# A change to a kernel

A Trainium2 kernel in Tile. Each change is traced through the code before it is run; then its result is given, and at the end why.

## The inputs

From the reference program:

~~~python
D_MODEL = 1024
BATCH = 1
SEQ = 512
DEPTH = 2
D_MIX = D_MODEL
LRU_WIDTH = D_MIX // 2
LRU_BLOCKS = 8
LRU_BLOCK = LRU_WIDTH // LRU_BLOCKS
LRU_CONV = 4
LRU_C = 8.0
RET_HEADS = 4
RET_WIDTH = D_MIX // 4
RET_HEAD_DIM = RET_WIDTH // RET_HEADS
RET_CHUNK = 128
ROPE_BASE = 10000.0
HG_HEADS = 4
HG_WIDTH = D_MIX // 4
HG_HEAD_DIM = HG_WIDTH // HG_HEADS
HG_CHUNK = 64
IN_SPLITS = [LRU_WIDTH, LRU_WIDTH] + [RET_WIDTH] * 4 + [HG_WIDTH] * 4
IN_COLS = sum(IN_SPLITS)
D_FF = ((8 * D_MODEL // 3 + 255) // 256) * 256
FFN_CONV = 3
NORM_EPS = 1e-6
kernel_name = "hymba_style_rglru_retention_hgrn2_convffn"
_drawn_inputs = setup_inputs
def setup_inputs(seed: int = 0) -> dict:
    key = jax.random.key(seed)
    ks = jax.random.split(key, 24)
    f32 = jnp.float32
    nrm = lambda k, shape, s: jax.random.normal(k, shape, f32) * s
    u = jax.random.uniform(ks[9], (DEPTH, LRU_WIDTH), f32, 0.9, 0.999)
    a0 = u ** (1.0 / LRU_C)
    lam = jnp.log(a0) - jnp.log1p(-a0)
    return {
        "x": nrm(ks[0], (BATCH, SEQ, D_MODEL), 1.0),
        "norm1_w": 1.0 + nrm(ks[1], (DEPTH, D_MODEL), 0.02),
        "w_in": nrm(ks[2], (DEPTH, D_MODEL, IN_COLS), D_MODEL ** -0.5),
        "lru_conv_w": nrm(ks[3], (DEPTH, LRU_CONV, LRU_WIDTH), LRU_CONV ** -0.5),
        "lru_conv_b": nrm(ks[4], (DEPTH, LRU_WIDTH), 0.01),
        "lru_wa": nrm(ks[5], (DEPTH, LRU_BLOCKS, LRU_BLOCK, LRU_BLOCK), LRU_BLOCK ** -0.5),
        "lru_ba": nrm(ks[6], (DEPTH, LRU_WIDTH), 0.01),
        "lru_wx": nrm(ks[7], (DEPTH, LRU_BLOCKS, LRU_BLOCK, LRU_BLOCK), LRU_BLOCK ** -0.5),
        "lru_bx": nrm(ks[8], (DEPTH, LRU_WIDTH), 0.01),
        "lru_lambda": lam,
        "ret_norm_w": 1.0 + nrm(ks[10], (DEPTH, RET_WIDTH), 0.02),
        "hg_lower_bounds": nrm(ks[11], (DEPTH, HG_WIDTH), 0.5),
        "hg_norm_w": 1.0 + nrm(ks[12], (DEPTH, HG_WIDTH), 0.02),
        "w_out": nrm(ks[13], (DEPTH, D_MIX, D_MODEL), D_MIX ** -0.5),
        "norm2_w": 1.0 + nrm(ks[14], (DEPTH, D_MODEL), 0.02),
        "ffn_w_up": nrm(ks[15], (DEPTH, D_MODEL, 2 * D_FF), D_MODEL ** -0.5),
        "ffn_conv_w": nrm(ks[16], (DEPTH, FFN_CONV, 2 * D_FF), FFN_CONV ** -0.5),
        "ffn_conv_b": nrm(ks[17], (DEPTH, 2 * D_FF), 0.01),
        "ffn_w_down": nrm(ks[18], (DEPTH, D_FF, D_MODEL), D_FF ** -0.5),
        "final_norm_w": 1.0 + nrm(ks[19], (D_MODEL,), 0.02),
    }
def setup_inputs(seed=0):
    import zlib
    import numpy as np
    out = dict(_drawn_inputs(seed))
    spreads = {}
    factors = {'lru_ba': 64.0,
     'lru_bx': 64.0,
     'ret_norm_w': 6.514,
     'hg_lower_bounds': 2.922,
     'hg_norm_w': 6.799,
     'norm2_w': 2.776,
     'ffn_conv_b': 5.553,
     'final_norm_w': 8.037,
     'lru_conv_b': 4.355}
    for name, (base, spread) in spreads.items():
        noise = np.random.default_rng([zlib.crc32(name.encode()), seed]).standard_normal(out[name].shape)
        drawn = base * np.exp(spread * noise) if base else spread * noise
        out[name] = __import__('jax').numpy.asarray(drawn.astype(out[name].dtype))
    for name, factor in factors.items():
        out[name] = (out[name] * factor).astype(out[name].dtype)
    return out
~~~

## The kernel

This version passes the check below.

~~~python
from contextlib import ExitStack
import concourse.bass as bass
import concourse.tile as tile
from concourse import mybir
from concourse._compat import with_exitstack
F32 = mybir.dt.float32
F32R = mybir.dt.float32r
U8 = mybir.dt.uint8
AF = mybir.ActivationFunctionType
ALU = mybir.AluOpType
PSUM = bass.MemoryType.PSUM
S = 512
D = 1024
DEPTH = 2
KD = D // 128
NC = S // 128
NU = 22
GROUPS = [6, 6, 5, 5]
LEVELS = [1, 2, 4, 8, 16, 32, 64]
EPS = 1e-6
PCOLS = {}
_o = 0
for _n, _w in (
    ("n1", 8), ("n2", 8), ("lcw", 16), ("lcb", 4), ("lba", 4), ("lbx", 4), ("lam", 4),
    ("rnw", 2), ("hnw", 2), ("lb", 2), ("fcw", 132), ("fcb", 44),
):
    PCOLS[_n] = _o
    _o += _w
PL = _o
CCOLS = {}
_o = 0
for _n, _w in (
    ("ident", 128), ("tri", 128), ("kdec", 16), ("hind", 2), ("hmean", 2), ("dmean", 1), ("eps", 1),
    ("cos", S), ("sin", S), ("G0", S), ("G1", S), ("mask", 448),
):
    CCOLS[_n] = (_o, _w)
    _o += _w
CW = _o
CSMALL = CCOLS["cos"][0]
WIN = (
    [("f", 2304), ("f", 2048), ("v", 2560, 0), ("v", 2560, 1), ("f", 2432), ("f", 2176)]
    + [("f", 1024), ("f", 1280), ("v", 1536, 0), ("v", 1536, 1), ("f", 1152), ("f", 1408)]
    + [("f", 128 * j) for j in range(4)]
    + [("f", 1792), ("f", 1920), ("f", 2816), ("f", 2944)]
    + [("f", 512 + 128 * j) for j in range(4)]
)
@with_exitstack
def kernel_body(ctx, tc, x_in, win, wout, wup, wdn, lruw, params, consts, out):
    nc = tc.nc
    V, A, G, T = nc.vector, nc.scalar, nc.gpsimd, nc.tensor
    const = ctx.enter_context(tc.tile_pool(name="const", bufs=1))
    xpool = ctx.enter_context(tc.tile_pool(name="xp", bufs=1))
    xwpool = ctx.enter_context(tc.tile_pool(name="xwp", bufs=1))
    rpool = ctx.enter_context(tc.tile_pool(name="rp", bufs=1))
    rawp = ctx.enter_context(tc.tile_pool(name="raw", bufs=3))
    wp = ctx.enter_context(tc.tile_pool(name="wp", bufs=4))
    mm_ps = ctx.enter_context(tc.tile_pool(name="mm", bufs=5, space=PSUM))
    sm_ps = ctx.enter_context(tc.tile_pool(name="sm", bufs=3, space=PSUM))
    prm = const.tile([128, DEPTH * PL + 8], F32, name="prm")
    nc.scalar.dma_start(out=prm, in_=params)
    x = []
    for k in range(KD):
        t = xpool.tile([128, S], F32, name=f"x{k}")
        nc.scalar.dma_start(out=t, in_=x_in[:, k, :])
        x.append(t)
    csm = const.tile([128, CSMALL], F32, name="csm")
    nc.scalar.dma_start(out=csm, in_=consts[:, 0:CSMALL])
    msk = const.tile([128, len(LEVELS), 64], U8, name="msk")
    mskf = rpool.tile([128, len(LEVELS) * 64], F32, name="sq")
    nc.scalar.dma_start(out=mskf, in_=consts[:, CW - len(LEVELS) * 64:CW])
    V.tensor_copy(out=msk.rearrange("p i r -> p (i r)"), in_=mskf)
    cbig = const.tile([128, 4 * S], F32, name="cbig")
    nc.scalar.dma_start(out=cbig, in_=consts[:, CSMALL:CSMALL + 4 * S])
    def cc(name):
        o, w = CCOLS[name]
        return csm[:, o:o + w] if o < CSMALL else cbig[:, o - CSMALL:o - CSMALL + w]
    ident, tri, kdec = cc("ident"), cc("tri"), cc("kdec")
    hind, hmean, dmean, eps = cc("hind"), cc("hmean"), cc("dmean"), cc("eps")
    gtab = [cc("G0"), cc("G1")]
    def pc(l, name, j=0, n=1):
        o = l * PL + PCOLS[name] + j
        return prm[:, o:o + n]
    def load_w(src):
        w = src.shape[1]
        raw = rawp.tile([128, 1024], F32, name="raw")
        nc.sync.dma_start(out=raw[:, :w], in_=src)
        wh = wp.tile([128, 1024], F32R, name="wh")
        wl = wp.tile([128, 1024], F32R, name="wl")
        A.activation(out=wh[:, :w], in_=raw[:, :w], func=AF.Copy)
        V.tensor_tensor(out=wl[:, :w], in0=raw[:, :w], in1=wh[:, :w].bitcast(F32), op=ALU.subtract)
        return wh, wl
    def mm3(ps, ah, al, bh, bl, start, stop):
        T.matmul(out=ps, lhsT=ah, rhs=bh, start=start, stop=False)
        T.matmul(out=ps, lhsT=ah, rhs=bl, start=False, stop=False)
        T.matmul(out=ps, lhsT=al, rhs=bh, start=False, stop=stop)
    def rsqrt_cols(pool, ps, shape, name):
        sd = pool.tile(shape, F32, name=f"{name}_sd")
        A.activation(out=sd, in_=ps, func=AF.Sqrt, bias=eps)
        rc = pool.tile(shape, F32, name=f"{name}_rc")
        V.reciprocal(out=rc, in_=sd)
        t = pool.tile(shape, F32, name=f"{name}_nt")
        V.tensor_tensor(out=t, in0=rc, in1=rc, op=ALU.mult)
        V.scalar_tensor_tensor(out=t, in0=ps, scalar=EPS, in1=t, op0=ALU.add, op1=ALU.mult)
        V.tensor_scalar(out=t, in0=t, scalar1=-0.5, scalar2=1.5, op0=ALU.mult, op1=ALU.add)
        V.tensor_tensor(out=rc, in0=rc, in1=t, op=ALU.mult)
        return rc
    def rms_cols(ssq, name):
        ps = sm_ps.tile([128, NC], F32, name=f"{name}_ps", tag="sm")
        for c in range(NC):
            T.matmul(out=ps[:, c:c + 1], lhsT=ssq[:, c * 128:(c + 1) * 128], rhs=dmean)
        rc = rsqrt_cols(rpool, ps, [128, NC], "rms")
        rps = sm_ps.tile([128, S], F32, name=f"{name}_rps", tag="sm")
        for c in range(NC):
            T.matmul(out=rps[:, c * 128:(c + 1) * 128], lhsT=rc[:, c:c + 1].to_broadcast([128, 128]), rhs=ident)
        rb = rpool.tile([128, S], F32, name="rb")
        A.activation(out=rb, in_=rps, func=AF.Copy)
        return rc, rb
    def norm(nw, name):
        xh, xl = [], []
        ssq = rpool.tile([128, S], F32, name="ssq")
        for k in range(KD):
            h = xwpool.tile([128, S], F32R, name=f"xh{k}")
            lo = xwpool.tile([128, S], F32R, name=f"xl{k}")
            A.activation(out=h, in_=x[k], func=AF.Copy, scale=nw(k))
            V.scalar_tensor_tensor(out=lo, in0=x[k], scalar=nw(k), in1=h.bitcast(F32),
                                   op0=ALU.mult, op1=ALU.subtract)
            xh.append(h)
            xl.append(lo)
            add_sq(ssq, k)
        rc, rb = rms_cols(ssq, name)
        return xh, xl, rc, rb
    def add_sq(ssq, k):
        if k == 0:
            A.activation(out=ssq, in_=x[0], func=AF.Square)
        else:
            sq = rpool.tile([128, S], F32, name="sq")
            A.activation(out=sq, in_=x[k], func=AF.Square)
            G.tensor_tensor(out=ssq, in0=ssq, in1=sq, op=ALU.add)
    lamc = const.tile([128, DEPTH, 4, 3], F32, name="lamc")
    lbc = const.tile([128, DEPTH, 2, 2], F32, name="lbc")
    def setup_small():
        tp = rpool
        for l in range(DEPTH):
            lam = pc(l, "lam", 0, 4)
            ab = tp.tile([128, 4], F32, name="sp_ab")
            V.tensor_scalar(out=ab, in0=lam, scalar1=-1.0, scalar2=None, op0=ALU.mult)
            rl = tp.tile([128, 4], F32, name="sp_rl")
            V.tensor_scalar(out=rl, in0=ab, scalar1=0.0, scalar2=None, op0=ALU.max)
            V.tensor_tensor(out=ab, in0=ab, in1=lam, op=ALU.max)
            e = tp.tile([128, 4], F32, name="sp_e")
            A.activation(out=e, in_=ab, func=AF.Exp, scale=-1.0)
            z = tp.tile([128, 4], F32, name="sp_z")
            V.tensor_scalar(out=z, in0=e, scalar1=2.0, scalar2=None, op0=ALU.add)
            V.reciprocal(out=z, in_=z)
            V.tensor_tensor(out=z, in0=z, in1=e, op=ALU.mult)
            z2 = tp.tile([128, 4], F32, name="sp_z2")
            V.tensor_tensor(out=z2, in0=z, in1=z, op=ALU.mult)
            s = tp.tile([128, 4], F32, name="sp_s")
            V.tensor_scalar(out=s, in0=z2, scalar1=1.0 / 17.0, scalar2=1.0 / 15.0, op0=ALU.mult, op1=ALU.add)
            for d in (13, 11, 9, 7, 5, 3, 1):
                V.tensor_tensor(out=s, in0=s, in1=z2, op=ALU.mult)
                V.tensor_scalar(out=s, in0=s, scalar1=1.0 / d, scalar2=None, op0=ALU.add)
            V.tensor_tensor(out=s, in0=s, in1=z, op=ALU.mult)
            V.scalar_tensor_tensor(out=s, in0=s, scalar=2.0, in1=rl, op0=ALU.mult, op1=ALU.add)
            for i, f in enumerate((-8.0, -16.0, 8.0)):
                V.tensor_scalar(out=lamc[:, l, :, i], in0=s, scalar1=f, scalar2=None, op0=ALU.mult)
        p0, p1 = pc(0, "lb", 0, 2), pc(1, "lb", 0, 2)
        mx = tp.tile([128, 2], F32, name="sm_m")
        V.tensor_tensor(out=mx, in0=p0, in1=p1, op=ALU.max)
        ex = tp.tile([128, 2, 2], F32, name="sm_e")
        V.tensor_tensor(out=ex[:, 0, :], in0=p0, in1=mx, op=ALU.subtract)
        V.tensor_tensor(out=ex[:, 1, :], in0=p1, in1=mx, op=ALU.subtract)
        A.activation(out=ex, in_=ex, func=AF.Exp)
        V.tensor_tensor(out=mx, in0=ex[:, 0, :], in1=ex[:, 1, :], op=ALU.add)
        V.reciprocal(out=mx, in_=mx)
        for l in range(DEPTH):
            V.tensor_tensor(out=ex[:, l, :], in0=ex[:, l, :], in1=mx, op=ALU.mult)
        V.tensor_tensor(out=ex[:, 1, :], in0=ex[:, 0, :], in1=ex[:, 1, :], op=ALU.add)
        for l in (1, 0):
            V.tensor_tensor(out=lbc[:, l, :, 0], in0=ex[:, l, :], in1=ex[:, 0, :], op=ALU.subtract)
            V.tensor_scalar(out=lbc[:, l, :, 1], in0=lbc[:, l, :, 0], scalar1=-1.0, scalar2=1.0,
                            op0=ALU.mult, op1=ALU.add)
    def mixers(l, xh, xl, rc, rb):
        ms = ExitStack()
        mp = ms.enter_context(tc.tile_pool(name=f"mix{l}", bufs=2, reuse_waits="tile"))
        wsrc = iter(range(len(WIN)))
        lw = mp.tile([128, 2, 4, 128], F32, name="lw", bufs=1)
        nc.sync.dma_start(out=lw, in_=lruw[l])
        def proj():
            wh, wl = load_w(win[l, next(wsrc)])
            ps = mm_ps.tile([128, S], F32, name="pps", tag="mm")
            for k in range(KD):
                sl = slice(k * 128, (k + 1) * 128)
                mm3(ps, wh[:, sl], wl[:, sl], xh[k], xl[k], k == 0, k == KD - 1)
            return ps
        def evac(name, **kw):
            ps = proj()
            t = mp.tile([128, S], F32, name=name, **kw)
            V.tensor_tensor(out=t, in0=ps, in1=rb, op=ALU.mult)
            return t
        def proj_v(name):
            ws = [load_w(win[l, next(wsrc)]) for _ in range(2)]
            v = mp.tile([128, NC, 256], F32, name=name, bufs=1)
            for c in range(NC):
                ps = mm_ps.tile([128, 256], F32, name="vps", tag="mm")
                ts = slice(c * 128, (c + 1) * 128)
                for k in range(KD):
                    wh, wl = ws[k // 4]
                    sl = slice((k % 4) * 256, (k % 4 + 1) * 256)
                    mm3(ps, xh[k][:, ts], xl[k][:, ts], wh[:, sl], wl[:, sl], k == 0, k == KD - 1)
                A.activation(out=v[:, c, :], in_=ps, func=AF.Copy, scale=rc[:, c:c + 1])
            return v
        def head_norm(src, name):
            sq = mp.tile([128, S], F32, name="sq", bufs=1)
            A.activation(out=sq, in_=src, func=AF.Square)
            ps = sm_ps.tile([128, NC, 2], F32, name=f"{name}_ps", tag="sm")
            for c in range(NC):
                T.matmul(out=ps[:, c, :], lhsT=sq[:, c * 128:(c + 1) * 128], rhs=hmean)
            hc = rsqrt_cols(mp, ps, [128, NC, 2], "hn")
            rps = sm_ps.tile([128, S], F32, name=f"{name}_rps", tag="sm")
            for c in range(NC):
                for h in range(2):
                    T.matmul(out=rps[64 * h:64 * h + 64, c * 128:(c + 1) * 128],
                             lhsT=hc[:, c, h:h + 1].to_broadcast([128, 64]), rhs=ident, skip_group_check=True)
            return rps
        def split_y(pool, src, name):
            h = pool.tile([128, S], F32R, name=f"{name}h", bufs=1)
            lo = pool.tile([128, S], F32R, name=f"{name}l", bufs=1)
            A.activation(out=h, in_=src, func=AF.Copy)
            V.tensor_tensor(out=lo, in0=src, in1=h.bitcast(F32), op=ALU.subtract)
            return h, lo
        def gated(on, nw, name):
            g = evac("ev", bufs=3)
            A.activation(out=g, in_=g, func=AF.Silu)
            V.scalar_tensor_tensor(out=g, in0=on, scalar=nw, in1=g, op0=ALU.mult, op1=ALU.mult)
            return split_y(mp, g, name)
        hp = ExitStack()
        hpool = hp.enter_context(tc.tile_pool(name=f"hg{l}", bufs=1, reuse_waits="tile"))
        def level(kt, qp, st, i, s):
            nb = 64 // s
            pl = sm_ps.tile([128, NC, 2, 64], F32, name="hg_pl", tag="sm")
            for c in range(NC):
                rhs = qp[:, :, c * 128:(c + 1) * 128].rearrange("p h (b t s) -> p h b t s", t=2, s=s)[:, :, :, 1, :]
                T.matmul(out=pl[:, c].rearrange("p h (b s) -> p h b s", s=s),
                         lhsT=kt[:, c * 128:(c + 1) * 128], rhs=rhs)
            V.copy_predicated(
                out=st.rearrange("p g (b t s) -> p g b t s", t=2, s=s)[:, :, :, 1, :],
                mask=msk[:, i, :].rearrange("p (b s) -> p b s", s=s).unsqueeze(1).to_broadcast([128, NC * 2, nb, s]),
                data=pl.rearrange("p c h (b s) -> p (c h) b s", s=s),
            )
        def extend(kt, qp, p, s):
            nb = S // (2 * s)
            pv = p[:, 0:2 * nb].rearrange("p (b t) -> p b t", t=2)
            kl = kt.rearrange("p (b t s) -> p b t s", t=2, s=s)[:, :, 0, :]
            G.tensor_tensor(out=kl, in0=kl, in1=pv[:, :, 1:2].to_broadcast([128, nb, s]), op=ALU.mult)
            qr = qp.rearrange("p h (b t s) -> p h b t s", t=2, s=s)[:, :, :, 1, :]
            V.tensor_tensor(out=qr, in0=qr,
                            in1=pv[:, :, 0].unsqueeze(1).unsqueeze(3).to_broadcast([128, 2, nb, s]), op=ALU.mult)
            p2 = hpool.tile([128, S // 2], F32, name="hg_p", bufs=2)
            V.tensor_tensor(out=p2[:, 0:nb], in0=pv[:, :, 0], in1=pv[:, :, 1], op=ALU.mult)
            return p2
        hv = None
        hon = []
        for ft in range(2):
            fp = evac("ev", bufs=3)
            f = hpool.tile([128, S], F32, name="hg_f", bufs=2)
            kt = hpool.tile([128, S], F32, name="hg_k", bufs=2)
            lb, olb = lbc[:, l, ft, 0:1], lbc[:, l, ft, 1:2]
            A.activation(out=f, in_=fp, func=AF.Sigmoid)
            A.activation(out=kt, in_=fp, func=AF.Sigmoid, scale=-1.0)
            V.tensor_scalar(out=f, in0=f, scalar1=olb, scalar2=lb, op0=ALU.mult, op1=ALU.add)
            V.tensor_scalar(out=kt, in0=kt, scalar1=olb, scalar2=None, op0=ALU.mult)
            q = evac("ev", bufs=3)
            A.activation(out=q, in_=q, func=AF.Silu)
            qk = mp.tile([128, S], F32, name="sq", bufs=1)
            G.tensor_tensor(out=qk, in0=q, in1=kt, op=ALU.mult)
            qp = hpool.tile([128, 2, S], F32, name="hg_qp")
            G.memset(qp, 0.0)
            for h in range(2):
                hs = slice(64 * h, 64 * h + 64)
                V.tensor_tensor(out=qp[hs, h, :], in0=q[hs, :], in1=f[hs, :], op=ALU.mult)
            dps = sm_ps.tile([128, NC, 2], F32, name="hg_dps", tag="sm")
            for c in range(NC):
                T.matmul(out=dps[:, c, :], lhsT=qk[:, c * 128:(c + 1) * 128], rhs=hind)
            st = hpool.tile([128, NC * 2, 128], F32, name="hg_st")
            V.tensor_tensor(out=st, in0=dps.rearrange("p c h -> p (c h)").unsqueeze(2).to_broadcast([128, NC * 2, 128]),
                            in1=ident.unsqueeze(1).to_broadcast([128, NC * 2, 128]), op=ALU.mult)
            if hv is None:
                hv = proj_v("hg_v")
            p = f
            for i, s in enumerate(LEVELS):
                level(kt, qp, st, i, s)
                p = extend(kt, qp, p, s)
            ps = sm_ps.tile([128, 2, 2, 128], F32, name="hg_p128", tag="sm")
            for j in range(2):
                c = 2 * j
                T.matmul(out=ps[:, j], lhsT=kt[:, c * 128:(c + 1) * 128], rhs=qp[:, :, (c + 1) * 128:(c + 2) * 128])
            s128 = hpool.tile([128, 2, 2, 128], F32, name="hg_s128")
            A.activation(out=s128, in_=ps, func=AF.Copy)
            p = extend(kt, qp, p, 128)
            s256 = []
            for m in range(2):
                ps = sm_ps.tile([128, 2, 256], F32, name="hg_p256", tag="sm")
                T.matmul(out=ps, lhsT=kt[:, m * 128:(m + 1) * 128], rhs=qp[:, :, 256:512])
                t = hpool.tile([128, 2, 256], F32, name=f"hg_s256_{m}")
                A.activation(out=t, in_=ps, func=AF.Copy)
                s256.append(t)
            ops = sm_ps.tile([128, S], F32, name="hg_o", tag="sm")
            def pv(c, n0, n1, sc, start):
                for h in range(2):
                    d0 = (2 * ft + h) * 64
                    T.matmul(out=ops[64 * h:64 * h + 64, n0:n1], lhsT=hv[:, c, d0:d0 + 64], rhs=sc(h),
                             start=start, stop=False, skip_group_check=True)
            pv(0, 256, 512, lambda h: s256[0][:, h, :], True)
            pv(1, 256, 512, lambda h: s256[1][:, h, :], False)
            pv(0, 128, 256, lambda h: s128[:, 0, h, :], False)
            pv(2, 384, 512, lambda h: s128[:, 1, h, :], False)
            for c in range(NC):
                pv(c, c * 128, (c + 1) * 128, lambda h: st[:, 2 * c + h, :], False)
            o = mp.tile([128, S], F32, name="hg_on")
            A.activation(out=o, in_=ops, func=AF.Copy)
            rps = head_norm(o, "hgn")
            V.tensor_tensor(out=o, in0=o, in1=rps, op=ALU.mult)
            hon.append(o)
        hp.close()
        lp = ExitStack()
        lpool = lp.enter_context(tc.tile_pool(name=f"lr{l}", bufs=1, reuse_waits="tile"))
        def rope(name):
            a = evac("ev", bufs=3)
            sw = mp.tile([128, S], F32, name="rp_s", bufs=1)
            for b in range(4):
                src = (b ^ 1) * 32
                nc.sync.dma_start(out=sw[b * 32:(b + 1) * 32, :], in_=a[src:src + 32, :])
            r = mp.tile([128, S], F32, name=name)
            V.tensor_tensor(out=r, in0=a, in1=cc("cos"), op=ALU.mult)
            G.tensor_tensor(out=sw, in0=sw, in1=cc("sin"), op=ALU.mult)
            V.tensor_tensor(out=r, in0=r, in1=sw, op=ALU.add)
            return r
        rv = None
        ron = []
        for ft in range(2):
            rq = rope("rq")
            rk = rope("rk")
            if rv is None:
                rv = proj_v("rv")
            ops = sm_ps.tile([128, S], F32, name="rt_o", tag="sm")
            for m in range(NC):
                n = S - 128 * m
                sts = []
                for h in range(2):
                    hd = 2 * ft + h
                    hs = slice(64 * h, 64 * h + 64)
                    ps = sm_ps.tile([128, S], F32, name="rt_ps", tag="sm")
                    T.matmul(out=ps[:, :n], lhsT=rk[hs, m * 128:(m + 1) * 128], rhs=rq[hs, m * 128:S])
                    st = mp.tile([128, S], F32, name="rt_st", bufs=3)
                    kd = kdec[:, hd * NC + m:hd * NC + m + 1]
                    V.scalar_tensor_tensor(out=st[:, 0:128], in0=ps[:, 0:128], scalar=kd, in1=tri,
                                           op0=ALU.mult, op1=ALU.mult)
                    if n > 128:
                        A.activation(out=st[:, 128:n], in_=ps[:, 128:n], func=AF.Copy, scale=kd)
                    sts.append(st)
                for h in range(2):
                    d0 = (2 * ft + h) * 64
                    T.matmul(out=ops[64 * h:64 * h + 64, m * 128:S], lhsT=rv[:, m, d0:d0 + 64], rhs=sts[h][:, :n],
                             start=m == 0, stop=False, skip_group_check=True)
            o = mp.tile([128, S], F32, name="rt_on")
            V.tensor_tensor(out=o, in0=ops, in1=gtab[ft], op=ALU.mult)
            rps = head_norm(o, "rtn")
            V.tensor_tensor(out=o, in0=o, in1=rps, op=ALU.mult)
            ron.append(o)
        hl = []
        for j in range(4):
            xr = evac("ev", bufs=3)
            xc = lpool.tile([128, S], F32, name="lr_xc")
            A.activation(out=xc, in_=xr, func=AF.Identity, scale=pc(l, "lcw", 3 * 4 + j), bias=pc(l, "lcb", j))
            for d in (1, 2, 3):
                V.scalar_tensor_tensor(out=xc[:, d:], in0=xr[:, :S - d], scalar=pc(l, "lcw", (3 - d) * 4 + j),
                                       in1=xc[:, d:], op0=ALU.mult, op1=ALU.add)
            gates = []
            for w, b in ((0, "lba"), (1, "lbx")):
                ps = sm_ps.tile([128, S], F32, name="lr_ps", tag="sm")
                T.matmul(out=ps, lhsT=lw[:, w, j, :], rhs=xc)
                g = lpool.tile([128, S], F32, name=f"lr_g{w}")
                A.activation(out=g, in_=ps, func=AF.Sigmoid, bias=pc(l, b, j))
                gates.append(g)
            r, ig = gates
            G.tensor_tensor(out=ig, in0=ig, in1=xc, op=ALU.mult)
            a = lpool.tile([128, S], F32, name="lr_a")
            a2 = lpool.tile([128, S], F32, name="lr_a2")
            A.activation(out=a, in_=r, func=AF.Exp, scale=lamc[:, l, j, 0:1])
            A.activation(out=a2, in_=r, func=AF.Exp, scale=lamc[:, l, j, 1:2])
            A.activation(out=r, in_=r, func=AF.Tanh, scale=lamc[:, l, j, 2:3])
            V.scalar_tensor_tensor(out=a2, in0=a2, scalar=1.0, in1=r, op0=ALU.add, op1=ALU.mult)
            A.activation(out=a2, in_=a2, func=AF.Sqrt)
            G.tensor_tensor(out=a2, in0=a2, in1=ig, op=ALU.mult)
            h = mp.tile([128, S], F32, name="lr_h", bufs=4)
            V.tensor_tensor_scan(out=h, data0=a, data1=a2, initial=0.0, op0=ALU.mult, op1=ALU.add)
            hl.append(h)
        yr = [gated(ron[ft], pc(l, "rnw", ft), f"yr{ft}") for ft in range(2)]
        yh = [gated(hon[ft], pc(l, "hnw", ft), f"yh{ft}") for ft in range(2)]
        yl = []
        for j in range(4):
            g = evac("ev", bufs=3)
            A.activation(out=g, in_=g, func=AF.Gelu_apprx_tanh)
            V.tensor_tensor(out=g, in0=g, in1=hl[j], op=ALU.mult)
            yl.append(split_y(lpool, g, f"yl{j}"))
        y = yl + yr + yh
        order = [4, 5, 6, 7, 0, 1, 2, 3]
        for m in range(KD):
            wh, wl = load_w(wout[l, m])
            ps = mm_ps.tile([128, S], F32, name="ops", tag="mm")
            for i, k in enumerate(order):
                sl = slice(k * 128, (k + 1) * 128)
                mm3(ps, wh[:, sl], wl[:, sl], y[k][0], y[k][1], i == 0, i == KD - 1)
            V.tensor_tensor(out=x[m], in0=x[m], in1=ps, op=ALU.add)
        lp.close()
        ms.close()
    def ffn(l, xh, xl, rb):
        fs = ExitStack()
        fp = fs.enter_context(tc.tile_pool(name=f"ffn{l}", bufs=2, reuse_waits="tile"))
        starts = [sum(GROUPS[:i]) for i in range(len(GROUPS))]
        g_t = {}
        def conv_up(t, name):
            wh, wl = load_w(wup[l, t])
            ps = mm_ps.tile([128, S], F32, name="ups", tag="mm")
            for k in range(KD):
                sl = slice(k * 128, (k + 1) * 128)
                mm3(ps, wh[:, sl], wl[:, sl], xh[k], xl[k], k == 0, k == KD - 1)
            hs = fp.tile([128, S], F32, name="hs")
            V.tensor_tensor(out=hs, in0=ps, in1=rb, op=ALU.mult)
            cv = fp.tile([128, S], F32, name=name)
            A.activation(out=cv, in_=hs, func=AF.Identity, scale=pc(l, "fcw", 88 + t), bias=pc(l, "fcb", t))
            for d in (1, 2):
                V.scalar_tensor_tensor(out=cv[:, d:], in0=hs[:, :S - d], scalar=pc(l, "fcw", (2 - d) * 44 + t),
                                       in1=cv[:, d:], op0=ALU.mult, op1=ALU.add)
            return cv
        def up(gi):
            for t in range(starts[gi], starts[gi] + GROUPS[gi]):
                ga = conv_up(t, "cg")
                A.activation(out=ga, in_=ga, func=AF.Silu)
                va = conv_up(t + NU, "cvv")
                V.tensor_tensor(out=va, in0=ga, in1=va, op=ALU.mult)
                h = fp.tile([128, S], F32R, name="gh", bufs=12)
                lo = fp.tile([128, S], F32R, name="gl", bufs=12)
                A.activation(out=h, in_=va, func=AF.Copy)
                V.tensor_tensor(out=lo, in0=va, in1=h.bitcast(F32), op=ALU.subtract)
                g_t[t] = (h, lo)
        def down(gi):
            n = GROUPS[gi]
            base = starts[gi] * 1024
            for m in range(KD):
                wh, wl = load_w(wdn[l, :, base + m * n * 128:base + (m + 1) * n * 128])
                ps = mm_ps.tile([128, S], F32, name="dps", tag="mm")
                for i in range(n):
                    h, lo = g_t[starts[gi] + i]
                    sl = slice(i * 128, (i + 1) * 128)
                    mm3(ps, wh[:, sl], wl[:, sl], h, lo, i == 0, i == n - 1)
                V.tensor_tensor(out=x[m], in0=x[m], in1=ps, op=ALU.add)
        up(0)
        up(1)
        down(0)
        up(2)
        down(1)
        up(3)
        down(2)
        down(3)
        fs.close()
    for l in range(DEPTH):
        xh, xl, rc, rb = norm(lambda k: pc(l, "n1", k), f"n1_{l}")
        if l == 0:
            setup_small()
        mixers(l, xh, xl, rc, rb)
        xh, xl, rc, rb = norm(lambda k: pc(l, "n2", k), f"n2_{l}")
        ffn(l, xh, xl, rb)
    ssq = rpool.tile([128, S], F32, name="ssq")
    for k in range(KD):
        add_sq(ssq, k)
    rc, rb = rms_cols(ssq, "nf")
    for k in range(KD):
        o = DEPTH * PL + k
        V.scalar_tensor_tensor(out=x[k], in0=x[k], scalar=prm[:, o:o + 1], in1=rb, op0=ALU.mult, op1=ALU.mult)
        nc.sync.dma_start(out=out[:, k, :], in_=x[k])
def _layout(inputs):
    import numpy as np
    a = {k: np.asarray(v) for k, v in inputs.items()}
    def cols(v):
        return v.reshape(-1, 128).T
    def tiles(w):
        k, c = w.shape[0] // 128, w.shape[1] // 128
        return w.reshape(k, 128, c, 128).transpose(2, 1, 0, 3).reshape(c, 128, k * 128)
    x = a["x"][0].T.reshape(KD, 128, S).transpose(1, 0, 2)
    win = []
    for l in range(DEPTH):
        w = a["w_in"][l]
        ts = []
        for e in WIN:
            if e[0] == "f":
                ts.append(tiles(w[:, e[1]:e[1] + 128])[0])
            else:
                h = w[512 * e[2]:512 * e[2] + 512, e[1]:e[1] + 256]
                ts.append(h.reshape(4, 128, 256).transpose(1, 0, 2).reshape(128, 1024))
        win.append(np.stack(ts))
    win = np.stack(win)
    wout = np.stack([tiles(a["w_out"][l]) for l in range(DEPTH)])
    wup = np.stack([tiles(a["ffn_w_up"][l]) for l in range(DEPTH)])
    wdn = []
    for l in range(DEPTH):
        r, parts = 0, []
        for n in GROUPS:
            parts += list(tiles(a["ffn_w_down"][l][r:r + n * 128]))
            r += n * 128
        wdn.append(np.concatenate(parts, axis=1))
    wdn = np.stack(wdn)
    lruw = np.zeros((DEPTH, 128, 2, 4, 128), a["lru_wa"].dtype)
    for i, nm in enumerate(("lru_wa", "lru_wx")):
        for b in range(8):
            o = 64 * (b % 2)
            lruw[:, o:o + 64, i, b // 2, o:o + 64] = a[nm][:, b]
    ps = []
    for l in range(DEPTH):
        ps += [
            cols(a["norm1_w"][l]), cols(a["norm2_w"][l]), cols(a["lru_conv_w"][l].reshape(-1)),
            cols(a["lru_conv_b"][l]), cols(a["lru_ba"][l]), cols(a["lru_bx"][l]), cols(a["lru_lambda"][l]),
            cols(a["ret_norm_w"][l]), cols(a["hg_norm_w"][l]), cols(a["hg_lower_bounds"][l]),
            cols(a["ffn_conv_w"][l].reshape(-1)), cols(a["ffn_conv_b"][l]),
        ]
    ps.append(cols(a["final_norm_w"]))
    params = np.concatenate(ps, axis=1)
    return [x, win, wout, wup, wdn, lruw, params] + _constants()
def _constants():
    import numpy as np
    f = np.float32
    c = np.zeros((128, CW), f)
    def put(name, v):
        o, w = CCOLS[name]
        c[:, o:o + w] = v
    i = np.arange(128)
    put("ident", np.eye(128))
    put("tri", (i[:, None] <= i[None, :]))
    lg = np.log1p(-np.exp2(-5.0 - np.arange(4)))
    kd = np.concatenate([np.exp(-lg[h] * (np.arange(NC)[None, :] * 128 + i[:, None])) * 0.125 for h in range(4)], axis=1)
    put("kdec", kd)
    hi = (i[:, None] // 64 == np.arange(2)[None, :])
    put("hind", hi)
    put("hmean", hi / 64.0)
    put("dmean", 1.0 / D)
    put("eps", EPS)
    inv = f(10000.0) ** (-np.arange(0, 64, 2, dtype=f) / f(64))
    ang = (np.arange(S, dtype=f)[:, None] * inv[None, :]).astype(f).astype(np.float64)
    put("cos", np.cos(ang).T[i % 32])
    put("sin", np.sin(ang).T[i % 32] * np.where(i % 64 < 32, -1.0, 1.0)[:, None])
    for ft in range(2):
        put(f"G{ft}", np.exp(lg[2 * ft + i // 64][:, None] * np.arange(S)[None, :]))
    m = np.zeros((128, len(LEVELS), 64), f)
    r = np.arange(64)
    for j, s in enumerate(LEVELS):
        b = (r // s) * 2 * s
        m[:, j, :] = (i[:, None] >= b[None, :]) & (i[:, None] < b[None, :] + s)
    put("mask", m.reshape(128, -1))
    return [c]
_NAMES = ["x", "win", "wout", "wup", "wdn", "lruw", "params", "consts"]
def kernel(**inputs):
    import numpy as np
    import concourse.bacc as bacc
    from concourse.bass_utils import run_bass_kernel_spmd
    nc = bacc.Bacc("TRN2", target_bir_lowering=False, num_devices=1)
    arrays, args = {}, []
    for name, v in zip(_NAMES, _layout(inputs)):
        v = np.ascontiguousarray(v)
        arrays[f"in_{name}_dram"] = v
        args.append(nc.dram_tensor(f"in_{name}_dram", v.shape, mybir.dt.from_np(v.dtype), kind="ExternalInput").ap())
    args.append(nc.dram_tensor("out_0_dram", (128, KD, S), F32, kind="ExternalOutput").ap())
    with tile.TileContext(nc) as tc:
        kernel_body(tc, *args)
    r = run_bass_kernel_spmd(nc, [arrays], core_ids=[0])
    o = r.results[0]["out_0_dram"]
    return np.ascontiguousarray(o.transpose(1, 0, 2).reshape(D, S).T).reshape(1, S, D)
~~~

## The check

Each version is built for the chip and then run in the instruction-level simulator with its race detector on. The run must end, and the outputs must be finite and agree with the reference within bounds. A version can fail by a data race, a semaphore race, a deadlock, NaN or inf, wrong values, a read of memory that it has not written, or a refusal by the build. The simulator fills memory that was never written with NaN and refuses most reads of bytes that still belong to an earlier tile. Tile gives a tile its slot at its first write; tiles of one tag take their slots in the order in which the code first writes them, while other ready work may be reordered; a deadlock over slots is found when the kernel is built.

## Change 1, to the kernel above

~~~diff
--- before.py
+++ after.py
@@ -39,10 +39,9 @@
 CSMALL = CCOLS["cos"][0]
 WIN = (
     [("f", 2304), ("f", 2048), ("v", 2560, 0), ("v", 2560, 1), ("f", 2432), ("f", 2176)]
+    + [("f", c + 128 * j) for b in (0, 2) for c in (0, 512) for j in (b, b + 1)]
     + [("f", 1024), ("f", 1280), ("v", 1536, 0), ("v", 1536, 1), ("f", 1152), ("f", 1408)]
-    + [("f", 128 * j) for j in range(4)]
-    + [("f", 1792), ("f", 1920), ("f", 2816), ("f", 2944)]
-    + [("f", 512 + 128 * j) for j in range(4)]
+    + [("f", 2816), ("f", 2944), ("f", 1792), ("f", 1920)]
 )
 @with_exitstack
 def kernel_body(ctx, tc, x_in, win, wout, wup, wdn, lruw, params, consts, out):
@@ -57,20 +56,17 @@
     mm_ps = ctx.enter_context(tc.tile_pool(name="mm", bufs=5, space=PSUM))
     sm_ps = ctx.enter_context(tc.tile_pool(name="sm", bufs=3, space=PSUM))
     prm = const.tile([128, DEPTH * PL + 8], F32, name="prm")
-    nc.scalar.dma_start(out=prm, in_=params)
-    x = []
-    for k in range(KD):
-        t = xpool.tile([128, S], F32, name=f"x{k}")
-        nc.scalar.dma_start(out=t, in_=x_in[:, k, :])
-        x.append(t)
     csm = const.tile([128, CSMALL], F32, name="csm")
-    nc.scalar.dma_start(out=csm, in_=consts[:, 0:CSMALL])
+    cbig = const.tile([128, 4 * S], F32, name="cbig")
     msk = const.tile([128, len(LEVELS), 64], U8, name="msk")
-    mskf = rpool.tile([128, len(LEVELS) * 64], F32, name="sq")
-    nc.scalar.dma_start(out=mskf, in_=consts[:, CW - len(LEVELS) * 64:CW])
-    V.tensor_copy(out=msk.rearrange("p i r -> p (i r)"), in_=mskf)
-    cbig = const.tile([128, 4 * S], F32, name="cbig")
-    nc.scalar.dma_start(out=cbig, in_=consts[:, CSMALL:CSMALL + 4 * S])
+    x = [xpool.tile([128, S], F32, name=f"x{k}") for k in range(KD)]
+    def load_x(k):
+        nc.sync.dma_start(out=x[k], in_=x_in[:, k, :])
+    def load_consts():
+        mskf = rpool.tile([128, len(LEVELS) * 64], F32, name="sq")
+        nc.sync.dma_start(out=mskf, in_=consts[:, CW - len(LEVELS) * 64:CW])
+        V.tensor_copy(out=msk.rearrange("p i r -> p (i r)"), in_=mskf)
+        nc.sync.dma_start(out=cbig, in_=consts[:, CSMALL:CSMALL + 4 * S])
     def cc(name):
         o, w = CCOLS[name]
         return csm[:, o:o + w] if o < CSMALL else cbig[:, o - CSMALL:o - CSMALL + w]
@@ -80,10 +76,14 @@
     def pc(l, name, j=0, n=1):
         o = l * PL + PCOLS[name] + j
         return prm[:, o:o + n]
+    ahead = []
+    def fetch(src):
+        raw = rawp.tile([128, 1024], F32, name="raw")
+        nc.sync.dma_start(out=raw[:, :src.shape[1]], in_=src)
+        return raw
     def load_w(src):
         w = src.shape[1]
-        raw = rawp.tile([128, 1024], F32, name="raw")
-        nc.sync.dma_start(out=raw[:, :w], in_=src)
+        raw = ahead.pop(0) if ahead else fetch(src)
         wh = wp.tile([128, 1024], F32R, name="wh")
         wl = wp.tile([128, 1024], F32R, name="wl")
         A.activation(out=wh[:, :w], in_=raw[:, :w], func=AF.Copy)
@@ -115,7 +115,7 @@
         rb = rpool.tile([128, S], F32, name="rb")
         A.activation(out=rb, in_=rps, func=AF.Copy)
         return rc, rb
-    def norm(nw, name):
+    def norm(nw, name, sq_inline=True):
         xh, xl = [], []
         ssq = rpool.tile([128, S], F32, name="ssq")
         for k in range(KD):
@@ -126,7 +126,11 @@
                                    op0=ALU.mult, op1=ALU.subtract)
             xh.append(h)
             xl.append(lo)
-            add_sq(ssq, k)
+            if sq_inline:
+                add_sq(ssq, k)
+        if not sq_inline:
+            for k in range(KD):
+                add_sq(ssq, k)
         rc, rb = rms_cols(ssq, name)
         return xh, xl, rc, rb
     def add_sq(ssq, k):
@@ -184,8 +188,7 @@
         ms = ExitStack()
         mp = ms.enter_context(tc.tile_pool(name=f"mix{l}", bufs=2, reuse_waits="tile"))
         wsrc = iter(range(len(WIN)))
-        lw = mp.tile([128, 2, 4, 128], F32, name="lw", bufs=1)
-        nc.sync.dma_start(out=lw, in_=lruw[l])
+        lpool = ms.enter_context(tc.tile_pool(name=f"lr{l}", bufs=2, reuse_waits="tile"))
         def proj():
             wh, wl = load_w(win[l, next(wsrc)])
             ps = mm_ps.tile([128, S], F32, name="pps", tag="mm")
@@ -198,9 +201,9 @@
             t = mp.tile([128, S], F32, name=name, **kw)
             V.tensor_tensor(out=t, in0=ps, in1=rb, op=ALU.mult)
             return t
-        def proj_v(name):
+        def proj_v(pool, name):
             ws = [load_w(win[l, next(wsrc)]) for _ in range(2)]
-            v = mp.tile([128, NC, 256], F32, name=name, bufs=1)
+            v = pool.tile([128, NC, 256], F32, name=name, bufs=1)
             for c in range(NC):
                 ps = mm_ps.tile([128, 256], F32, name="vps", tag="mm")
                 ts = slice(c * 128, (c + 1) * 128)
@@ -223,9 +226,9 @@
                     T.matmul(out=rps[64 * h:64 * h + 64, c * 128:(c + 1) * 128],
                              lhsT=hc[:, c, h:h + 1].to_broadcast([128, 64]), rhs=ident, skip_group_check=True)
             return rps
-        def split_y(pool, src, name):
-            h = pool.tile([128, S], F32R, name=f"{name}h", bufs=1)
-            lo = pool.tile([128, S], F32R, name=f"{name}l", bufs=1)
+        def split_y(src, name):
+            h = mp.tile([128, S], F32R, name=f"{name}h", bufs=1)
+            lo = mp.tile([128, S], F32R, name=f"{name}l", bufs=1)
             A.activation(out=h, in_=src, func=AF.Copy)
             V.tensor_tensor(out=lo, in0=src, in1=h.bitcast(F32), op=ALU.subtract)
             return h, lo
@@ -233,7 +236,7 @@
             g = evac("ev", bufs=3)
             A.activation(out=g, in_=g, func=AF.Silu)
             V.scalar_tensor_tensor(out=g, in0=on, scalar=nw, in1=g, op0=ALU.mult, op1=ALU.mult)
-            return split_y(mp, g, name)
+            return split_y(g, name)
         hp = ExitStack()
         hpool = hp.enter_context(tc.tile_pool(name=f"hg{l}", bufs=1, reuse_waits="tile"))
         def level(kt, qp, st, i, s):
@@ -286,7 +289,7 @@
             V.tensor_tensor(out=st, in0=dps.rearrange("p c h -> p (c h)").unsqueeze(2).to_broadcast([128, NC * 2, 128]),
                             in1=ident.unsqueeze(1).to_broadcast([128, NC * 2, 128]), op=ALU.mult)
             if hv is None:
-                hv = proj_v("hg_v")
+                hv = proj_v(hpool, "hg_v")
             p = f
             for i, s in enumerate(LEVELS):
                 level(kt, qp, st, i, s)
@@ -323,15 +326,56 @@
             V.tensor_tensor(out=o, in0=o, in1=rps, op=ALU.mult)
             hon.append(o)
         hp.close()
-        lp = ExitStack()
-        lpool = lp.enter_context(tc.tile_pool(name=f"lr{l}", bufs=1, reuse_waits="tile"))
+        y = {}
+        lw = lpool.tile([128, 2, 4, 128], F32, name="lw", bufs=1)
+        nc.sync.dma_start(out=lw, in_=lruw[l])
+        for b in (0, 2):
+            js = (b, b + 1)
+            xcs, gts, av, uv = {}, {}, {}, {}
+            for j in js:
+                xr = evac("ev", bufs=3)
+                xc = lpool.tile([128, S], F32, name="lr_xc")
+                A.activation(out=xc, in_=xr, func=AF.Identity, scale=pc(l, "lcw", 3 * 4 + j), bias=pc(l, "lcb", j))
+                for d in (1, 2, 3):
+                    V.scalar_tensor_tensor(out=xc[:, d:], in0=xr[:, :S - d], scalar=pc(l, "lcw", (3 - d) * 4 + j),
+                                           in1=xc[:, d:], op0=ALU.mult, op1=ALU.add)
+                xcs[j] = xc
+            for j in js:
+                gts[j] = []
+                for w, bn in ((0, "lba"), (1, "lbx")):
+                    ps = sm_ps.tile([128, S], F32, name="lr_ps", tag="sm")
+                    T.matmul(out=ps, lhsT=lw[:, w, j, :], rhs=xcs[j])
+                    g = lpool.tile([128, S], F32, name=f"lr_g{w}")
+                    A.activation(out=g, in_=ps, func=AF.Sigmoid, bias=pc(l, bn, j))
+                    gts[j].append(g)
+            for j in js:
+                r, ig = gts[j]
+                G.tensor_tensor(out=ig, in0=ig, in1=xcs[j], op=ALU.mult)
+                a = lpool.tile([128, S], F32, name="lr_a")
+                a2 = lpool.tile([128, S], F32, name="lr_a2")
+                A.activation(out=a, in_=r, func=AF.Exp, scale=lamc[:, l, j, 0:1])
+                A.activation(out=a2, in_=r, func=AF.Exp, scale=lamc[:, l, j, 1:2])
+                A.activation(out=r, in_=r, func=AF.Tanh, scale=lamc[:, l, j, 2:3])
+                V.scalar_tensor_tensor(out=a2, in0=a2, scalar=1.0, in1=r, op0=ALU.add, op1=ALU.mult)
+                av[j], uv[j] = a, a2
+            for j in js:
+                A.activation(out=uv[j], in_=uv[j], func=AF.Sqrt)
+                G.tensor_tensor(out=uv[j], in0=uv[j], in1=gts[j][1], op=ALU.mult)
+                V.tensor_tensor_scan(out=gts[j][1], data0=av[j], data1=uv[j], initial=0.0, op0=ALU.mult, op1=ALU.add)
+            gs = [evac("ev", bufs=3) for _ in js]
+            for j, g in zip(js, gs):
+                A.activation(out=g, in_=g, func=AF.Gelu_apprx_tanh)
+                V.tensor_tensor(out=g, in0=g, in1=gts[j][1], op=ALU.mult)
+                y[j] = split_y(g, f"y{j}")
+        rs = ExitStack()
+        rp2 = rs.enter_context(tc.tile_pool(name=f"rt{l}", bufs=2, reuse_waits="tile"))
         def rope(name):
             a = evac("ev", bufs=3)
-            sw = mp.tile([128, S], F32, name="rp_s", bufs=1)
+            sw = rp2.tile([128, S], F32, name="rp_s", bufs=1)
             for b in range(4):
                 src = (b ^ 1) * 32
                 nc.sync.dma_start(out=sw[b * 32:(b + 1) * 32, :], in_=a[src:src + 32, :])
-            r = mp.tile([128, S], F32, name=name)
+            r = rp2.tile([128, S], F32, name=name)
             V.tensor_tensor(out=r, in0=a, in1=cc("cos"), op=ALU.mult)
             G.tensor_tensor(out=sw, in0=sw, in1=cc("sin"), op=ALU.mult)
             V.tensor_tensor(out=r, in0=r, in1=sw, op=ALU.add)
@@ -342,7 +386,7 @@
             rq = rope("rq")
             rk = rope("rk")
             if rv is None:
-                rv = proj_v("rv")
+                rv = proj_v(rp2, "rv")
             ops = sm_ps.tile([128, S], F32, name="rt_o", tag="sm")
             for m in range(NC):
                 n = S - 128 * m
@@ -352,7 +396,7 @@
                     hs = slice(64 * h, 64 * h + 64)
                     ps = sm_ps.tile([128, S], F32, name="rt_ps", tag="sm")
                     T.matmul(out=ps[:, :n], lhsT=rk[hs, m * 128:(m + 1) * 128], rhs=rq[hs, m * 128:S])
-                    st = mp.tile([128, S], F32, name="rt_st", bufs=3)
+                    st = rp2.tile([128, S], F32, name="rt_st", bufs=3)
                     kd = kdec[:, hd * NC + m:hd * NC + m + 1]
                     V.scalar_tensor_tensor(out=st[:, 0:128], in0=ps[:, 0:128], scalar=kd, in1=tri,
                                            op0=ALU.mult, op1=ALU.mult)
@@ -368,52 +412,23 @@
             rps = head_norm(o, "rtn")
             V.tensor_tensor(out=o, in0=o, in1=rps, op=ALU.mult)
             ron.append(o)
-        hl = []
-        for j in range(4):
-            xr = evac("ev", bufs=3)
-            xc = lpool.tile([128, S], F32, name="lr_xc")
-            A.activation(out=xc, in_=xr, func=AF.Identity, scale=pc(l, "lcw", 3 * 4 + j), bias=pc(l, "lcb", j))
-            for d in (1, 2, 3):
-                V.scalar_tensor_tensor(out=xc[:, d:], in0=xr[:, :S - d], scalar=pc(l, "lcw", (3 - d) * 4 + j),
-                                       in1=xc[:, d:], op0=ALU.mult, op1=ALU.add)
-            gates = []
-            for w, b in ((0, "lba"), (1, "lbx")):
-                ps = sm_ps.tile([128, S], F32, name="lr_ps", tag="sm")
-                T.matmul(out=ps, lhsT=lw[:, w, j, :], rhs=xc)
-                g = lpool.tile([128, S], F32, name=f"lr_g{w}")
-                A.activation(out=g, in_=ps, func=AF.Sigmoid, bias=pc(l, b, j))
-                gates.append(g)
-            r, ig = gates
-            G.tensor_tensor(out=ig, in0=ig, in1=xc, op=ALU.mult)
-            a = lpool.tile([128, S], F32, name="lr_a")
-            a2 = lpool.tile([128, S], F32, name="lr_a2")
-            A.activation(out=a, in_=r, func=AF.Exp, scale=lamc[:, l, j, 0:1])
-            A.activation(out=a2, in_=r, func=AF.Exp, scale=lamc[:, l, j, 1:2])
-            A.activation(out=r, in_=r, func=AF.Tanh, scale=lamc[:, l, j, 2:3])
-            V.scalar_tensor_tensor(out=a2, in0=a2, scalar=1.0, in1=r, op0=ALU.add, op1=ALU.mult)
-            A.activation(out=a2, in_=a2, func=AF.Sqrt)
-            G.tensor_tensor(out=a2, in0=a2, in1=ig, op=ALU.mult)
-            h = mp.tile([128, S], F32, name="lr_h", bufs=4)
-            V.tensor_tensor_scan(out=h, data0=a, data1=a2, initial=0.0, op0=ALU.mult, op1=ALU.add)
-            hl.append(h)
-        yr = [gated(ron[ft], pc(l, "rnw", ft), f"yr{ft}") for ft in range(2)]
-        yh = [gated(hon[ft], pc(l, "hnw", ft), f"yh{ft}") for ft in range(2)]
-        yl = []
-        for j in range(4):
-            g = evac("ev", bufs=3)
-            A.activation(out=g, in_=g, func=AF.Gelu_apprx_tanh)
-            V.tensor_tensor(out=g, in0=g, in1=hl[j], op=ALU.mult)
-            yl.append(split_y(lpool, g, f"yl{j}"))
-        y = yl + yr + yh
-        order = [4, 5, 6, 7, 0, 1, 2, 3]
-        for m in range(KD):
-            wh, wl = load_w(wout[l, m])
-            ps = mm_ps.tile([128, S], F32, name="ops", tag="mm")
-            for i, k in enumerate(order):
-                sl = slice(k * 128, (k + 1) * 128)
-                mm3(ps, wh[:, sl], wl[:, sl], y[k][0], y[k][1], i == 0, i == KD - 1)
-            V.tensor_tensor(out=x[m], in0=x[m], in1=ps, op=ALU.add)
-        lp.close()
+        rs.close()
+        def out_proj(part, order):
+            for t in range(4):
+                wh, wl = load_w(wout[l, part, t])
+                for i in range(2):
+                    m = 2 * t + i
+                    ps = mm_ps.tile([128, S], F32, name="ops", tag="mm")
+                    for n, k in enumerate(order):
+                        o = (i * 4 + k % 4) * 128
+                        mm3(ps, wh[:, o:o + 128], wl[:, o:o + 128], y[k][0], y[k][1], n == 0, n == 3)
+                    V.tensor_tensor(out=x[m], in0=x[m], in1=ps, op=ALU.add)
+        out_proj(0, (0, 1, 2, 3))
+        for ft in range(2):
+            y[6 + ft] = gated(hon[ft], pc(l, "hnw", ft), f"y{2 + ft}")
+        for ft in range(2):
+            y[4 + ft] = gated(ron[ft], pc(l, "rnw", ft), f"y{ft}")
+        out_proj(1, (6, 7, 4, 5))
         ms.close()
     def ffn(l, xh, xl, rb):
         fs = ExitStack()
@@ -466,7 +481,16 @@
         down(3)
         fs.close()
     for l in range(DEPTH):
-        xh, xl, rc, rb = norm(lambda k: pc(l, "n1", k), f"n1_{l}")
+        if l == 0:
+            nc.sync.dma_start(out=prm, in_=params)
+            load_x(0)
+            ahead.append(fetch(win[0, 0]))
+            for k in range(1, KD):
+                load_x(k)
+            nc.sync.dma_start(out=csm, in_=consts[:, 0:CSMALL])
+            ahead.append(fetch(win[0, 1]))
+            load_consts()
+        xh, xl, rc, rb = norm(lambda k: pc(l, "n1", k), f"n1_{l}", sq_inline=l > 0)
         if l == 0:
             setup_small()
         mixers(l, xh, xl, rc, rb)
@@ -501,7 +525,9 @@
                 ts.append(h.reshape(4, 128, 256).transpose(1, 0, 2).reshape(128, 1024))
         win.append(np.stack(ts))
     win = np.stack(win)
-    wout = np.stack([tiles(a["w_out"][l]) for l in range(DEPTH)])
+    wout = np.stack([
+        np.stack([tiles(a["w_out"][l][512 * h:512 * h + 512]).reshape(4, 2, 128, 512).transpose(0, 2, 1, 3).reshape(4, 128, 1024)
+                  for h in range(2)]) for l in range(DEPTH)])
     wup = np.stack([tiles(a["ffn_w_up"][l]) for l in range(DEPTH)])
     wdn = []
     for l in range(DEPTH):
~~~

### Trace

1. The diff, hunk by hunk.
- `WIN`: LRU columns move ahead of retention; gates reordered.
- Setup: `prm`, `csm`, `cbig`, `msk`, `x` are declared early; loads move to `nc.sync` and later code.
- `ahead`/`fetch`: `raw` tiles (tag `raw`, 3 slots) may be filled before `load_w`.
- `norm`: `sq_inline` can delay the squares.
- `mixers`: `lpool` opens early with 2 slots; `lw` moves into it; `proj_v` takes a pool.
- `split_y` always uses `mp`, tags `y0h`…`y3l`, one slot each.
- LRU runs in two pairs, and the scan writes over `gts[j][1]`.
- Retention scratch goes to `rp2`.
- `out_proj` runs in two halves; `wout` is re-laid out on the host.

2. Does `win[l, next(wsrc)]` still meet the right columns? Indices 0–5 are the unchanged HGRN set. The new comprehension gives 0, 128, 512, 640, then 256, 384, 768, 896. The pair loop for b=0 takes two `xr` (0, 128), then `gs` (512, 640); for b=2, 256, 384, then 768, 896. Those are the x part and the gate part of channels j. Retention then takes 1024, 1280, two v halves, 1152, 1408. Last come `hon` gates with 2816, 2944 and `ron` gates with 1792, 1920, matching the new call order. The count is 6+8+6+4 = 24, as before.

3. Does the prefetch give `load_w` the right bytes? `ahead` holds `win[0,0]` and `win[0,1]`. The first `load_w` is `fp` with index 0, the second `q` with index 1; norm and `setup_small` load no weights. After two pops `ahead` is empty and `fetch(src)` runs. Two of three `raw` slots are held early, and the third serves the next fetch; each is released by the A copy and the V subtract in `load_w`, so no fetch waits on a later one.

4. Is anything read before its moved load? Slicing `csm` into `ident`, `eps` and so on only forms views. In code order `prm`, `x0`…`x7`, `csm`, `msk`, `cbig` are all written before `norm(... n1_0)`, whose first reads are `x[0]` and `nw(0)`. `dmean` and `ident` are read in `rms_cols`, `msk` in `level`, `cbig` in `rope` and `gtab`. `lamc` and `lbc` are filled by `setup_small` before `mixers`. `mskf` shares the `rp` tag `sq`: the copy into `msk` reads it before `add_sq` first writes that slot again. With `sq_inline=False`, k=0 writes `ssq`, k=1…7 add to it, and `rms_cols` follows.

5. Are the LRU slots enough for pairs? Tags `lr_xc`, `lr_g0`, `lr_g1`, `lr_a`, `lr_a2` have 2 slots. For b=0 each gets two tiles. For b=2, j=2 reuses j=0's slots: `lr_xc` was last read by the gate matmul and the G multiply, `lr_a` by the scan, `lr_g1` by `V.tensor_tensor(out=g, in0=g, in1=gts[j][1]...)`. All stand before the b=2 writes. `ev` has 3 slots: xr0, xr1, gs0 fill them, gs1 takes xr0's, whose four convolution reads precede it. For b=2, two `xr` then two `gs` take slots whose final readers, the `split_y` operations, are earlier. No tile waits on something that needs its own slot.

6. Does the scan destroy a live value? `G.tensor_tensor(out=uv[j], in0=uv[j], in1=gts[j][1])` reads `ig`; the scan then writes `gts[j][1]` from `av[j]` and `uv[j]`. Its output overlaps neither source, and the dependence on G's read is a tracked write-after-read across engines. The later product with `g` reads the scan result. `r` is overwritten by Tanh only after both Exp reads. The recurrence is unchanged.

7. Can reuse of tags `y0`…`y3` corrupt or stall? LRU j=0…3 fill `y0h/l`…`y3h/l`. `out_proj(0, (0,1,2,3))` reads all of them, and only afterwards `gated(hon[ft], ..., f"y{2 + ft}")` reuses `y2`, `y3` and `gated(ron...)` reuses `y0`, `y1`. The new first writes wait for the matmuls of `out_proj(0)`, which need only `wh`, `wl`, `mm` banks and earlier y tiles. Thus no cycle; `y[6]`, `y[7]`, `y[4]`, `y[5]` each have their own slot in part 1.

8. Does the `wout` layout fit the indexing? `tiles` on 512 rows gives (8, 128, 512). The reshape to (4, 2, 128, 512), transpose to (4, 128, 2, 512) and flattening put output tile m = 2t+i at column i·512 + kk·128. The code uses `o = (i * 4 + k % 4) * 128`. For k=6, i=1: o = 6·128 = 768 = 512 + 2·128, the third 128 rows of the second half, which are HGRN rows 768–895. For k=4, i=0: o=0, rows 512–639, retention. The last t=3, i=1 gives m=7.

9. Accumulation: each half has four `mm3`, so twelve matmuls in one bank, start at n=0 and stop at n=3, the first clearing written bits as the Trainium skill's PSUM page asks. Each `ps` has its own `mm` tile. `x[m]` gets two adds, tracked through the tile; both projections use `xh`, which no add touches. The gated projections after part 0 read `xh` and `rb`, still the norm's values.

10. Pool lifetimes: `hv` is in `hpool`, read only before `hp.close()`. `rv`, `rq`, `rk`, `rt_st`, `rp_s` are read before `rs.close()`. `hon` and `ron` stay in `mp` with 2 slots each, read by `gated`. `lpool` opens under `hpool` and outlives it; `mp` and `lpool` close in reverse order at `ms.close()`. Nesting holds.

11. Space per partition: permanent pools about 110 KiB (const 12, x 16, xw 32, rp 6.5, raw 12, w 32). `mp` is now about 32 KiB, `lpool` 24 (lw 4 + 20), `hpool` 28, `rp2` 20. The peak is about 194 KiB against about 208; the old peak was about 204.

12. Operand legality: G's new operands `ig`, `xcs`, `uv` are all SBUF; the scan and Gelu read SBUF; `lr_ps` is read by A. DMAs on `nc.sync` are plain float32, contiguous along the row.

13. Weighing: no step leaves a fault. The riskiest accesses are the reused `y` slots, closed by `out_proj(0, ...)` standing before every `gated`, and the in-place scan, closed by the G multiply reading `ig` first. The forecast is a pass, with small residual doubt about slot scheduling.

Verdict before the run: it passes the check (chance of passing: 88 in 100).

### Result

The version passed the check.

## Why change 1 passed

A near version read memory that it had not written, or went out of bounds:

~~~text
RuntimeError: Attempt to read data for sbuf tensor csm_80 (id: 7) accessed memory that's uninitialized
~~~

From that version to this one:

~~~diff
--- before.py
+++ after.py
@@ -64,5 +64,4 @@
         nc.sync.dma_start(out=x[k], in_=x_in[:, k, :])
     def load_consts():
-        nc.sync.dma_start(out=csm, in_=consts[:, 0:CSMALL])
         mskf = rpool.tile([128, len(LEVELS) * 64], F32, name="sq")
         nc.sync.dma_start(out=mskf, in_=consts[:, CW - len(LEVELS) * 64:CW])
@@ -78,8 +77,12 @@
         o = l * PL + PCOLS[name] + j
         return prm[:, o:o + n]
+    ahead = []
+    def fetch(src):
+        raw = rawp.tile([128, 1024], F32, name="raw")
+        nc.sync.dma_start(out=raw[:, :src.shape[1]], in_=src)
+        return raw
     def load_w(src):
         w = src.shape[1]
-        raw = rawp.tile([128, 1024], F32, name="raw")
-        nc.sync.dma_start(out=raw[:, :w], in_=src)
+        raw = ahead.pop(0) if ahead else fetch(src)
         wh = wp.tile([128, 1024], F32R, name="wh")
         wl = wp.tile([128, 1024], F32R, name="wl")
@@ -481,9 +484,13 @@
         if l == 0:
             nc.sync.dma_start(out=prm, in_=params)
-            for k in range(KD):
+            load_x(0)
+            ahead.append(fetch(win[0, 0]))
+            for k in range(1, KD):
                 load_x(k)
+            nc.sync.dma_start(out=csm, in_=consts[:, 0:CSMALL])
+            ahead.append(fetch(win[0, 1]))
+            load_consts()
         xh, xl, rc, rb = norm(lambda k: pc(l, "n1", k), f"n1_{l}", sq_inline=l > 0)
         if l == 0:
-            load_consts()
             setup_small()
         mixers(l, xh, xl, rc, rb)
~~~

The moved constant loads were the weakest place. `norm` ends in `rms_cols`, whose first matmuls take `rhs=dmean`; `rsqrt_cols` then uses `bias=eps`, and the second matmul group uses `rhs=ident`. All three are slices of `csm`. Declaring `csm` early gives a name, not bytes. What keeps it right is `nc.sync.dma_start(out=csm, in_=consts[:, 0:CSMALL])`, which the code writes before `xh, xl, rc, rb = norm(...)`.

The near version kept that load inside `load_consts()` and called `load_consts()` after `norm`. The code thus wrote the read first, leaving the later DMA nothing to supply to it. The message names `csm_80` as uninitialized but not the reader; it is likely the `dmean` matmul, the first use of `csm` in code order. The differing lines take the load out of `load_consts` and place it, then `load_consts()`, ahead of `norm`.

The deciding rule is from the check as stated and the message: the bytes of a tile must be written before a plain matmul or a bias reads them in program order. What the near version would give on a chip was not run.

The trace in hindsight. The forecast was right. Step 4 decided it: it lists `csm` among the tiles written before `norm(... n1_0)` and finds `dmean` and `ident` read in `rms_cols`.

Step 5 is false in "take slots whose final readers, the `split_y` operations, are earlier": in rotation, the b=2 first `xr` takes the slot of xr1, last read by the convolution, and the last gate takes that `xr`'s slot, likewise.

Step 9 is false in "both projections use `xh`": `out_proj` reads `y[k]`; the gate projections read `xh`.

The pass settles the slot doubt left in step 13.

To carry over. When a change moves constant loads away from their tile declarations, find the first instruction that reads any slice of each tile, helpers such as `rms_cols` included, and check that the load is written before that call.
